# A change to a kernel

A Trainium2 kernel in Tile for eight cores. Each change is traced through the code before it is run; then its result is given, and at the end why.

## The reference

~~~python
import math
import jax
import jax.numpy as jnp
from jax import lax
import numpy as np
D_MODEL = 4096
BATCH = 1
SEQ = 256
DEPTH = 1
HEAD_DIM = 128
N_SB_HEADS = 16
N_DIL_HEADS = 16
SB_WIDTH = N_SB_HEADS * HEAD_DIM
DIL_WIDTH = N_DIL_HEADS * HEAD_DIM
MIX_WIDTH = SB_WIDTH + DIL_WIDTH
SPLIT_SIZES = (SB_WIDTH, SB_WIDTH, SB_WIDTH, SB_WIDTH, DIL_WIDTH, DIL_WIDTH, DIL_WIDTH, DIL_WIDTH)
IN_COLS = sum(SPLIT_SIZES)
SPLIT_POINTS = tuple(sum(SPLIT_SIZES[:i + 1]) for i in range(len(SPLIT_SIZES) - 1))
Q_BLOCK = 128
DIL_PAIRS = ((128, 1), (512, 4), (2048, 16))
ALIBI_MAX_BIAS = 8.0
EPS = 1e-6
kernel_name = 'hybrid_stickbreak_dilated_block'
def rmsnorm(x, g):
    xf = x.astype(jnp.float32)
    y = xf * lax.rsqrt(jnp.mean(xf * xf, axis=-1, keepdims=True) + EPS)
    return (y * g.astype(jnp.float32)).astype(x.dtype)
def split_heads(t, n_heads):
    b, s, _ = t.shape
    return t.reshape(b, s, n_heads, HEAD_DIM).transpose(0, 2, 1, 3)
def head_rmsnorm_merge(y, g):
    b, h, s, d = y.shape
    yf = y.astype(jnp.float32)
    yf = yf * lax.rsqrt(jnp.mean(yf * yf, axis=-1, keepdims=True) + EPS)
    return yf.transpose(0, 2, 1, 3).reshape(b, s, h * d) * g.astype(jnp.float32)
def alibi_slopes(n_heads):
    return jnp.exp2(-ALIBI_MAX_BIAS * jnp.arange(1, n_heads + 1, dtype=jnp.float32) / n_heads)
def stick_breaking_attention(q, k, v):
    b, h, s, d = q.shape
    nb = s // Q_BLOCK
    inv_sqrt_d = 1.0 / math.sqrt(d)
    kf = k.astype(jnp.float32)
    vf = v.astype(jnp.float32)
    qb = q.astype(jnp.float32).reshape(b, h, nb, Q_BLOCK, d).transpose(2, 0, 1, 3, 4)
    k_pos = jnp.arange(s)
    def one_block(args):
        qi, blk = args
        z = jnp.einsum('bhqd,bhkd->bhqk', qi, kf) * inv_sqrt_d
        q_pos = blk * Q_BLOCK + jnp.arange(Q_BLOCK)
        mask = k_pos[None, :] < q_pos[:, None]
        log_beta = jax.nn.log_sigmoid(z)
        log_one_minus = jnp.where(mask, jax.nn.log_sigmoid(-z), 0.0)
        suffix = lax.cumsum(log_one_minus, axis=3, reverse=True) - log_one_minus
        a = jnp.where(mask, jnp.exp(log_beta + suffix), 0.0)
        return jnp.einsum('bhqk,bhkd->bhqd', a, vf)
    out = lax.map(one_block, (qb, jnp.arange(nb)))
    return out.transpose(1, 2, 0, 3, 4).reshape(b, h, s, d)
def dilated_branch(q, k, v, slopes, window, dilation):
    b, h, s, d = q.shape
    n = window // dilation
    L = s // dilation
    Lp = -(-L // n) * n
    nb = Lp // n
    inv_sqrt_d = 1.0 / math.sqrt(d)
    def to_local(t):
        t = t.astype(jnp.float32).reshape(b, h, L, dilation, d).transpose(0, 1, 3, 2, 4)
        t = jnp.pad(t, ((0, 0), (0, 0), (0, 0), (0, Lp - L), (0, 0)))
        return t.reshape(b, h, dilation, nb, n, d)
    def with_prev(t):
        prev = jnp.pad(t, ((0, 0), (0, 0), (0, 0), (1, 0), (0, 0), (0, 0)))[:, :, :, :-1]
        return jnp.concatenate([prev, t], axis=4)
    ql = to_local(q)
    kw = with_prev(to_local(k))
    vw = with_prev(to_local(v))
    qi = jnp.arange(n)[:, None]
    ki = jnp.arange(2 * n)[None, :] - n
    steps = qi - ki
    blk = jnp.arange(nb)[:, None, None]
    valid = (steps >= 0)[None] & (steps <= n)[None] & ((blk * n + ki[None]) >= 0)
    dist = (steps * dilation).astype(jnp.float32)
    sc = jnp.einsum('bhrnqd,bhrnkd->bhrnqk', ql, kw) * inv_sqrt_d
    sc = sc - slopes[None, :, None, None, None, None] * dist
    sc = jnp.where(valid, sc, -jnp.inf)
    m = jnp.max(sc, axis=-1, keepdims=True)
    p = jnp.exp(sc - m)
    den = jnp.sum(p, axis=-1, keepdims=True)
    num = jnp.einsum('bhrnqk,bhrnkd->bhrnqd', p, vw)
    def from_local(t):
        x_dim = t.shape[-1]
        t = t.reshape(b, h, dilation, Lp, x_dim)[:, :, :, :L]
        return t.transpose(0, 1, 3, 2, 4).reshape(b, h, s, x_dim)
    return from_local(num), from_local(den), from_local(m)
def dilated_attention(q, k, v):
    slopes = alibi_slopes(q.shape[1])
    parts = [dilated_branch(q, k, v, slopes, w, r) for (w, r) in DIL_PAIRS]
    m_all = parts[0][2]
    for part in parts[1:]:
        m_all = jnp.maximum(m_all, part[2])
    num = sum(pn * jnp.exp(pm - m_all) for (pn, _, pm) in parts)
    den = sum(pd * jnp.exp(pm - m_all) for (_, pd, pm) in parts)
    return num / den
def setup_float32(seed: int = 0) -> dict:
    key = jax.random.key(0)
    ks = jax.random.split(key, 10)
    x = jax.random.normal(ks[0], (BATCH, SEQ, D_MODEL), jnp.float32)
    c = jax.random.normal(ks[1], (BATCH, D_MODEL), jnp.float32)
    w_ada = jax.random.normal(ks[2], (DEPTH, D_MODEL, 3 * D_MODEL), jnp.float32) * D_MODEL ** -0.5
    b_ada = 0.01 * jax.random.normal(ks[3], (DEPTH, 3 * D_MODEL), jnp.float32)
    g_norm = 1.0 + 0.1 * jax.random.normal(ks[4], (DEPTH, D_MODEL), jnp.float32)
    w_in = jax.random.normal(ks[5], (DEPTH, D_MODEL, IN_COLS), jnp.float32) * D_MODEL ** -0.5
    g_sb = 1.0 + 0.1 * jax.random.normal(ks[6], (DEPTH, SB_WIDTH), jnp.float32)
    g_dil = 1.0 + 0.1 * jax.random.normal(ks[7], (DEPTH, DIL_WIDTH), jnp.float32)
    w_out = jax.random.normal(ks[8], (DEPTH, MIX_WIDTH, D_MODEL), jnp.float32) * MIX_WIDTH ** -0.5
    g_final = 1.0 + 0.1 * jax.random.normal(ks[9], (D_MODEL,), jnp.float32)
    return {'x': x, 'c': c, 'w_ada': w_ada, 'b_ada': b_ada, 'g_norm': g_norm,
            'w_in': w_in, 'g_sb': g_sb, 'g_dil': g_dil, 'w_out': w_out, 'g_final': g_final}
def reference_float32(x, c, w_ada, b_ada, g_norm, w_in, g_sb, g_dil, w_out, g_final):
    cs = jax.nn.silu(c.astype(jnp.float32))
    for layer in range(DEPTH):
        mod = cs @ w_ada[layer].astype(jnp.float32) + b_ada[layer].astype(jnp.float32)
        shift, scale, gate = jnp.split(mod, 3, axis=-1)
        h = rmsnorm(x, g_norm[layer]).astype(jnp.float32) * (1.0 + scale[:, None, :]) + shift[:, None, :]
        proj = jnp.einsum('bsd,de->bse', h.astype(x.dtype), w_in[layer])
        sb_q, sb_k, sb_v, sb_z, dl_q, dl_k, dl_v, dl_z = jnp.split(proj, SPLIT_POINTS, axis=-1)
        y_sb = stick_breaking_attention(split_heads(sb_q, N_SB_HEADS), split_heads(sb_k, N_SB_HEADS),
                                        split_heads(sb_v, N_SB_HEADS))
        y_sb = head_rmsnorm_merge(y_sb, g_sb[layer]) * jax.nn.silu(sb_z.astype(jnp.float32))
        y_dl = dilated_attention(split_heads(dl_q, N_DIL_HEADS), split_heads(dl_k, N_DIL_HEADS),
                                 split_heads(dl_v, N_DIL_HEADS))
        y_dl = head_rmsnorm_merge(y_dl, g_dil[layer]) * jax.nn.silu(dl_z.astype(jnp.float32))
        y = jnp.concatenate([y_sb, y_dl], axis=-1).astype(x.dtype)
        out = jnp.einsum('bse,ed->bsd', y, w_out[layer])
        x = x + (gate[:, None, :] * out.astype(jnp.float32)).astype(x.dtype)
    return rmsnorm(x, g_final)
_drawn_inputs = setup_float32
def setup_float32(seed=0):
    import zlib
    import numpy as np
    out = dict(_drawn_inputs(seed))
    spreads = {}
    factors = {'b_ada': 4.867}
    for name, (base, spread) in spreads.items():
        noise = np.random.default_rng([zlib.crc32(name.encode()), seed]).standard_normal(out[name].shape)
        drawn = base * np.exp(spread * noise) if base else spread * noise
        out[name] = jnp.asarray(drawn.astype(out[name].dtype))
    for name, factor in factors.items():
        out[name] = (out[name] * factor).astype(out[name].dtype)
    return out
def setup_inputs():
    return {k: jnp.asarray(v).astype(jnp.bfloat16) for k, v in setup_float32(0).items()}
def reference(**inputs):
    out = reference_float32(**{k: v.astype(jnp.float32) for k, v in inputs.items()})
    return jax.tree.map(lambda v: v.astype(jnp.bfloat16), out)
~~~

## The kernel

This version passes the check below.

~~~python
import math
import numpy as np
import concourse.bass as bass
from concourse import mybir
from concourse.libnrt import PhysicalAddress, get_dma_mask_from_physical, logical_to_physical_core_id
NCORES = 8
D = 4096
S = 256
KT = D // 128
EPS = 1e-6
F32 = mybir.dt.float32
BF16 = mybir.dt.bfloat16
AF = mybir.ActivationFunctionType
ALU = mybir.AluOpType
GROUP = [list(range(NCORES))]
AXES = ("core_a", "core_b", "hbm")
def input_shard_spec():
    return {
        "g_sb": (None, AXES),
        "g_dil": (None, AXES),
        "w_out": (None, None, AXES),
        "g_final": (AXES,),
    }
def _constants():
    import ml_dtypes
    i = np.arange(128)
    ident = np.eye(128)
    ntri = -(i[:, None] >= i[None, :]).astype(np.float64)
    nones = -np.ones((128, 128))
    mean = np.full((128, 128), 1.0 / 128)
    neg = np.where(i[:, None] >= i[None, :], -1e30, 0.0)
    return np.concatenate([ident, ntri, nones, mean, neg], axis=1).astype(ml_dtypes.bfloat16)
def _dilated_bias():
    slopes = 2.0 ** (-8.0 * np.arange(1, 17) / 16)
    q = np.arange(S)[:, None]
    k = np.arange(S)[None, :]
    dist = q - k
    mult = ((dist >= 0) & (dist <= 128)).astype(int)
    for r in (4, 16):
        mult = mult + ((dist >= 0) & (dist % r == 0))
    logm = np.where(mult > 0, np.log(np.maximum(mult, 1)), 0.0)
    out = np.zeros((NCORES, 128, 2, 384), np.float32)
    for h in range(16):
        b = np.where(mult > 0, -slopes[h] * dist + logm, -1e30)
        out[h // 2, :, h % 2, 0:128] = b[0:128, 0:128]
        out[h // 2, :, h % 2, 128:384] = b[128:256, :]
    return out.reshape(NCORES, 128, 768)
def kernel(tc, ins, outs):
    nc = tc.nc
    out = outs[0]
    x, c, w_ada, b_ada = ins["x"], ins["c"], ins["w_ada"], ins["b_ada"]
    g_norm, w_in, g_sb, g_dil = ins["g_norm"], ins["w_in"], ins["g_sb"], ins["g_dil"]
    w_out, g_final = ins["w_out"], ins["g_final"]
    const_d = nc.inline_tensor(_constants(), name="const_bf")
    bias_d = nc.inline_tensor(_dilated_bias(), name="dil_bias")
    with (
        tc.sbuf_pool(name="const", bufs=1) as cp,
        tc.sbuf_pool(name="wts", bufs=21) as wp,
        tc.sbuf_pool(name="work", bufs=2) as wk,
        tc.psum_pool(name="pj", bufs=3) as pj,
        tc.psum_pool(name="pa", bufs=2) as pa,
        tc.psum_pool(name="pm", bufs=3) as pm,
    ):
        nc.scalar.preload_act_table_set("natural_log_exp_and_others")
        xr = cp.tile([128, 2, D], BF16, name="xr")
        def load_x(eng, rt, lo):
            eng.dma_start(out=xr[:, rt, lo:lo + 2048], in_=x[0, rt * 128:(rt + 1) * 128, lo:lo + 2048])
        crow = cp.tile([32, 128], BF16, name="crow")
        nc.sync.dma_start(out=crow[:], in_=c[0, :].rearrange("(a b) -> a b", b=128))
        cst = cp.tile([128, 640], BF16, name="cst")
        nc.sync.dma_start(out=cst[:], in_=const_d[:, :])
        load_x(nc.scalar, 0, 0)
        load_x(nc.scalar, 0, 2048)
        load_x(nc.sync, 1, 0)
        load_x(nc.sync, 1, 2048)
        pid_s = nc.sync.partition_id()
        pid_g = nc.gpsimd.partition_id()
        ident, ntri = cst[:, 0:128], cst[:, 128:256]
        nones, mean, neg = cst[:, 256:384], cst[:, 384:512], cst[:, 512:640]
        vec = cp.tile([108, 128], BF16, name="vec")
        bias = cp.tile([128, 768], F32, name="bias")
        nc.gpsimd.dma_start(out=vec[0:64, :], in_=b_ada[0, 0:8192].rearrange("(a b) -> a b", b=128))
        nc.gpsimd.dma_start(out=vec[64:96, :], in_=g_norm[0, :].rearrange("(a b) -> a b", b=128))
        nc.gpsimd.dma_start(out=vec[96:98, :], in_=g_sb[0, :].rearrange("(a b) -> a b", b=128))
        nc.gpsimd.dma_start(out=vec[98:100, :], in_=g_dil[0, :].rearrange("(a b) -> a b", b=128))
        nc.gpsimd.dma_start(out=vec[104:108, :], in_=g_final[:].rearrange("(a b) -> a b", b=128))
        nc.gpsimd.dma_start(
            out=vec[100:104, :],
            in_=b_ada[0, bass.ds(pid_g * 512 + 8192, 512)].rearrange("(a b) -> a b", b=128),
        )
        def late_loads():
            nc.sync.dma_start(out=bias[:], in_=bias_d[bass.ds(pid_s, 1), :, :].rearrange("a p f -> (a p) f"))
        xs = cp.tile([128, 2, 512], BF16, name="xs")
        ones32 = cp.tile([128, 1], F32, name="ones32")
        nc.vector.memset(ones32[:], 1.0)
        ones_col = cp.tile([128, 1], BF16, name="ones_col")
        nc.vector.memset(ones_col[:], 1.0)
        eps = cp.tile([128, 1], F32, name="eps")
        nc.vector.memset(eps[:], EPS)
        warm = cp.tile([128, 1], F32, name="warm")
        nc.scalar.activation(out=warm[:], in_=eps[:], func=AF.Ln)
        stream = []
        def wload(src, name, pieces=1):
            t = wp.tile([128, 8 * 256], BF16, name=name, tag="w")
            w = t[:].rearrange("p (k f) -> p k f", f=src.shape[-1])
            n = src.shape[1] // pieces
            for i in range(0, src.shape[1], n):
                d = nc.sync.dma_start(out=w[:, i:i + n, :], in_=src[:, i:i + n, :])
                depth = 3 if pieces == 1 else 4
                if len(stream) >= depth:
                    tc.add_manual_dep(
                        d.ins, stream[-depth].ins.name,
                        mybir.DependencyInfo(mybir.DependencyClass.Sync, mybir.DependencyReason.DATA),
                        reason="bounded DMA queue",
                    )
                stream.append(d)
            return w
        mod_off = (pid_s >> 2) * (D - 1024) + pid_s * 256
        def load_mod(quarter, q4):
            return wload(
                w_ada[0, q4 * 1024:(q4 + 1) * 1024, bass.ds(mod_off + quarter * 1024, 256)].rearrange(
                    "(k p) f -> p k f", p=128
                ), f"ada{quarter}{q4}",
            )
        def load_gate(q8):
            return wload(
                w_ada[0, q8 * 512:(q8 + 1) * 512, bass.ds(pid_s * 512 + 2 * D, 512)].rearrange(
                    "(k p) f -> p k f", p=128
                ), f"gate{q8}", 2,
            )
        def load_in(group, q4, pieces=1):
            return wload(
                w_in[0, q4 * 1024:(q4 + 1) * 1024, bass.ds(pid_s * 256 + group * 2048, 256)].rearrange(
                    "(k p) f -> p k f", p=128
                ), f"win{group}{q4}", pieces,
            )
        def load_out(q8):
            return wload(
                w_out[0, q8 * 512:(q8 + 1) * 512, :].rearrange("(k p) f -> p k f", p=128), f"wout{q8}", 2,
            )
        order = tc.manual_schedule(engines={mybir.EngineType.PE, mybir.EngineType.Activation, mybir.EngineType.DVE, mybir.EngineType.Pool})
        order.__enter__()
        cs = cp.tile([128, 32], BF16, name="cs")
        csf = cp.tile([128, 32], F32, name="csf")
        ident32 = cp.tile([128, 128], F32, name="ident32")
        order_in = (1, 0, 2, 3, 5, 4, 7, 6)
        win, wmod = {}, {}
        for q4 in range(4):
            wmod[0, q4] = load_mod(0, q4)
        sq = cp.tile([128, D], BF16, name="sq", tag="ys")
        sq2 = cp.tile([128, 1024], BF16, name="sq2", tag="yd")
        ss = cp.tile([128, 2, 6], F32, name="ss")
        rs = cp.tile([128, 2], F32, name="rs")
        diag = cp.tile([128, 2, 128], BF16, name="diag")
        hT = cp.tile([128, KT, S], BF16, name="hT", tag="hT")
        def squares_act(rt, i, lo, n):
            nc.scalar.activation(
                out=sq[:, 0:n], in_=xr[:, rt, lo:lo + n], func=AF.Square, accum_out=ss[:, rt, i:i + 1]
            )
        def squares_dve(rt, i, lo, n):
            return nc.vector.tensor_tensor_reduce(
                out=sq2[:, 0:n], in0=xr[:, rt, lo:lo + n], in1=xr[:, rt, lo:lo + n], scale=1.0, scalar=0.0,
                op0=ALU.mult, op1=ALU.add, accum_out=ss[:, rt, i:i + 1],
            )
        def rms(rt, n):
            r1 = rs[:, rt:rt + 1]
            nc.vector.tensor_reduce(out=r1, in_=ss[:, rt, 0:n], axis=mybir.AxisListType.X, op=ALU.add)
            nc.scalar.activation(out=r1, in_=r1, func=AF.Ln, scale=1.0 / D, bias=eps[:])
            nc.scalar.activation(out=r1, in_=r1, func=AF.Exp, scale=-0.5)
            nc.vector.tensor_scalar(out=diag[:, rt, :], in0=ident, scalar1=r1, scalar2=None, op0=ALU.mult)
        def transpose_x(rt, g):
            pool, tag = ((pa, "a"), (pj, "j"))[g % 2]
            tp = pool.tile([128, 4, 128], F32, name="tp", tag=tag)
            for j in range(4):
                kt = g * 4 + j
                nc.tensor.matmul(
                    tp[:, j, :], lhsT=xr[:, rt, kt * 128:(kt + 1) * 128], rhs=diag[:, rt, :],
                    start=(j == 0), stop=True, skip_group_check=True,
                )
            return tp
        def keep_x(rt, g, tp, on_act):
            dst = hT[:, g * 4:(g + 1) * 4, rt * 128:(rt + 1) * 128]
            if on_act:
                nc.scalar.copy(out=dst, in_=tp[:])
            else:
                nc.vector.tensor_copy(out=dst, in_=tp[:])
        def matvec(ps, nb, kt, w, first, last):
            n = w.shape[1]
            for k in range(n):
                for b in range(nb):
                    nc.tensor.matmul(
                        ps[:, b:b + 1], lhsT=w[:, k, b * 128:(b + 1) * 128], rhs=cs[:, kt + k:kt + k + 1],
                        start=(first and k == 0 and b == 0), stop=(last and k == n - 1), skip_group_check=True,
                    )
        mod_ps = {}
        sent = []
        def mod_chunks(quarter, chunks):
            if 0 in chunks:
                mod_ps[quarter] = pm.tile([128, 2], F32, name="modps", tag="m")
            for i in chunks:
                matvec(mod_ps[quarter], 2, i * 8, wmod[quarter, i], i == 0, i == 3)
        def mac(acc, w, kt, ks):
            for k in ks:
                s1 = csf[:, kt + k:kt + k + 1]
                if kt + k == mac_first[0]:
                    nc.vector.tensor_scalar(out=acc[:], in0=w[:, k, :], scalar1=s1, scalar2=None, op0=ALU.mult)
                else:
                    nc.vector.scalar_tensor_tensor(
                        out=acc[:], in0=w[:, k, :], scalar=s1, in1=acc[:], op0=ALU.mult, op1=ALU.add
                    )
        mac_first = [16]
        def mac_sum(ps, acc, nb):
            for b in range(nb):
                nc.tensor.matmul(
                    ps[:, b:b + 1], lhsT=acc[:, b * 128:(b + 1) * 128], rhs=ones32[:],
                    start=False, stop=True, skip_group_check=True,
                )
        def mod_send(quarter):
            mcol = cp.tile([128, 2], F32, name="mcol")
            sent.append(nc.vector.tensor_copy(out=mcol[:], in_=mod_ps[quarter][:]))
            mall = cp.tile([128, 8, 2], F32, name="mall")
            with tc.collective(replica_groups=GROUP, shared_outs=[mall[:]], sems=1) as cc:
                inc = cc.remote_dma_broadcast_einops(
                    mall[:], mcol[:], remote_sem=cc.sems[0], repeat="R p c -> S p R c"
                )
                cc.wait_inc(cc.sems[0], inc, acquire=[mall[:]])
            return mall
        def mod_cols(quarter, mall):
            m = mall[:].rearrange("p r c -> p (r c)")
            lo, hi = quarter * 8, quarter * 8 + 8
            sh = cp.tile([128, 8], F32, name="sh")
            sc = cp.tile([128, 8], F32, name="sc")
            nc.vector.tensor_tensor(out=sc[:], in0=m[:, 8:16], in1=cols[:, 64 + lo:64 + hi], op=ALU.mult)
            nc.vector.tensor_tensor(out=sh[:], in0=m[:, 0:8], in1=cols[:, lo:hi], op=ALU.add)
            nc.vector.tensor_tensor(out=sc[:], in0=sc[:], in1=g1[:, lo:hi], op=ALU.add)
            return sc, sh
        def mod_tile(dst, src, s1, s2, on_act):
            if on_act:
                nc.scalar.activation(out=dst, in_=src, func=AF.Identity, scale=s1, bias=s2)
            else:
                nc.vector.tensor_scalar(
                    out=dst, in0=src, scalar1=s1, scalar2=s2, op0=ALU.mult, op1=ALU.add
                )
        def mod_apply(quarter, mall):
            sc, sh = mod_cols(quarter, mall)
            for i in range(8):
                h = hT[:, quarter * 8 + i, :]
                mod_tile(h, h, sc[:, i:i + 1], sh[:, i:i + 1], i % 3 == 2)
        def proj(group, quarter, between=None):
            ps = pj.tile([128, 2, 256], F32, name="psj", tag="j")
            w = win[group, quarter]
            for k in range(8):
                if k == 4 and between is not None:
                    between()
                kt = quarter * 8 + k
                for t in range(2):
                    sl = slice(t * 128, (t + 1) * 128)
                    if group % 4 == 2:
                        nc.tensor.matmul(ps[:, t, :], lhsT=hT[:, kt, sl], rhs=w[:, k, :],
                                         start=(k == 0 and t == 0), stop=(k == 7), skip_group_check=True)
                    else:
                        nc.tensor.matmul(ps[:, t, :], lhsT=w[:, k, sl], rhs=hT[:, kt, :],
                                         start=(k == 0 and t == 0), stop=(k == 7), skip_group_check=True)
            return ps
        inv = 1.0 / math.sqrt(128.0)
        accs = cp.tile([128, 8, 2, 256], F32, name="accs")
        acc = {g: accs[:, g, :, :] for g in range(8)}
        def accumulate(group, quarter, out=None, between=None):
            ps = proj(group, quarter, between)
            scale = inv if group % 4 == 0 else 1.0
            if quarter == 0:
                nc.scalar.mul(out=acc[group], in_=ps[:], mul=scale)
            else:
                out = acc[group] if out is None else out
                nc.vector.scalar_tensor_tensor(
                    out=out, in0=ps[:], scalar=scale, in1=acc[group], op0=ALU.mult, op1=ALU.add
                )
        def kqv(group, name, between=None):
            t = wk.tile([128, 2, S], BF16, name=name)
            accumulate(group, 3, t[:], between)
            return t
        def silu_log(group):
            na = wk.tile([128, 2, S], F32, name="na")
            nc.scalar.activation(out=na[:], in_=acc[group], func=AF.Abs)
            nc.scalar.activation(out=na[:], in_=na[:], func=AF.Exp, scale=-1.0)
            nc.scalar.activation(out=na[:], in_=na[:], func=AF.Ln, bias=1.0)
            return na
        def silu_exp(group, na):
            nc.vector.scalar_tensor_tensor(
                out=na[:], in0=acc[group], scalar=0.0, in1=na[:], op0=ALU.min, op1=ALU.subtract
            )
            nc.scalar.activation(out=na[:], in_=na[:], func=AF.Exp)
        def silu_gain(group, gcol, na):
            z = acc[group]
            for h in range(2):
                nc.vector.scalar_tensor_tensor(
                    out=na[:, h, :], in0=z[:, h, :], scalar=gcol[:, h:h + 1], in1=na[:, h, :],
                    op0=ALU.mult, op1=ALU.mult,
                )
        def attend(probs, v):
            yps = pm.tile([128, 2, S], F32, name="yps", tag="m")
            for h in range(2):
                a = probs[h]
                nc.tensor.matmul(
                    yps[:, h, :], lhsT=v[:, 0, h * 128:(h + 1) * 128], rhs=a[:, 0:256],
                    start=(h == 0), stop=False, skip_group_check=True,
                )
                nc.tensor.matmul(
                    yps[:, h, 128:256], lhsT=v[:, 1, h * 128:(h + 1) * 128], rhs=a[:, 256:384],
                    start=False, stop=True, skip_group_check=True,
                )
            y2 = wk.tile([128, 2, S], BF16, name="y2")
            nc.scalar.activation(out=y2[:], in_=yps[:], func=AF.Square)
            return yps, y2
        def head_rstd(yps, y2, gain):
            msp = pm.tile([128, 2, S], F32, name="msp", tag="m")
            nc.tensor.matmul(
                msp[:].rearrange("p a b -> p (a b)"), lhsT=mean, rhs=y2[:].rearrange("p a b -> p (a b)"),
                start=True, stop=True,
            )
            nc.vector.tensor_tensor(out=gain[:], in0=yps[:], in1=gain[:], op=ALU.mult)
            rstd = wk.tile([128, 2, S], F32, name="rstd")
            nc.scalar.activation(out=rstd[:], in_=msp[:], func=AF.Ln, bias=eps[:])
            nc.scalar.activation(out=rstd[:], in_=rstd[:], func=AF.Exp, scale=-0.5)
            return rstd
        def exchange(gain, rstd, yT, every):
            nc.vector.tensor_tensor(out=yT[:], in0=gain[:], in1=rstd[:], op=ALU.mult)
            with tc.collective(replica_groups=GROUP, shared_outs=[every[:]], sems=1) as cc:
                inc = cc.remote_dma_broadcast_einops(
                    every[:], yT[:].rearrange("p h s -> p (h s)"), remote_sem=cc.sems[0],
                    repeat="R p f -> S p R f",
                )
                cc.wait_inc(cc.sems[0], inc, acquire=[every[:]])
        def mm(o, l, r, first=False):
            nc.tensor.matmul(o, lhsT=l, rhs=r, start=first, stop=True, skip_group_check=True)
        def sb_scores(kT, qT):
            zs, sps = [], []
            for h in range(2):
                z = pa.tile([128, 384], F32, name="z", tag="a")
                mm(z[:, 0:256], kT[:, h, 0:128], qT[:, h, :], True)
                mm(z[:, 256:384], kT[:, h, 128:256], qT[:, h, 128:256])
                mm(z[:, 0:128], ident, neg)
                mm(z[:, 256:384], ident, neg)
                zs.append(z)
            es = [wk.tile([128, 384], F32, name="e") for _ in range(2)]
            for h in range(2):
                nc.scalar.activation(out=es[h][:], in_=zs[h][:], func=AF.Abs)
            for h in range(2):
                nc.scalar.activation(out=es[h][:], in_=es[h][:], func=AF.Exp, scale=-1.0)
            for h in range(2):
                nc.scalar.activation(out=es[h][:], in_=es[h][:], func=AF.Ln, bias=1.0)
                sp = wk.tile([128, 384], BF16, name="sp")
                nc.vector.scalar_tensor_tensor(
                    out=sp[:], in0=zs[h][:], scalar=0.0, in1=es[h][:], op0=ALU.max, op1=ALU.add
                )
                sps.append(sp)
            return zs, sps
        def sb_probs(zs, sps):
            probs = []
            for z, sp in zip(zs, sps):
                mm(z[:, 0:256], ntri, sp[:, 0:256])
                mm(z[:, 128:256], nones, sp[:, 256:384])
                mm(z[:, 256:384], ntri, sp[:, 256:384])
                a = wk.tile([128, 384], BF16, name="a")
                nc.scalar.activation(out=a[:], in_=z[:], func=AF.Exp)
                probs.append(a)
            return probs
        parts = ((0, 128), (128, 384))
        def dil_scores(kT, qT):
            zs = []
            for h in range(2):
                z = pa.tile([128, 384], F32, name="zd", tag="a")
                mm(z[:, 0:128], qT[:, h, 0:128], kT[:, h, 0:128], True)
                mm(z[:, 128:384], qT[:, h, 128:256], kT[:, h, :])
                zs.append(z)
            return zs
        def dil_exp(z, h):
            s = wk.tile([128, 384], F32, name="s")
            nc.vector.tensor_tensor(out=s[:], in0=z[:], in1=bias[:, h * 384:(h + 1) * 384], op=ALU.add)
            m = wk.tile([128, 2], F32, name="m")
            p = wk.tile([128, 384], BF16, name="p")
            den = wk.tile([128, 2], F32, name="den")
            for t, (lo, hi) in enumerate(parts):
                nc.vector.tensor_reduce(
                    out=m[:, t:t + 1], in_=s[:, lo:hi], axis=mybir.AxisListType.X, op=ALU.max, negate=True
                )
                nc.scalar.activation(
                    out=p[:, lo:hi], in_=s[:, lo:hi], func=AF.Exp, bias=m[:, t:t + 1],
                    accum_out=den[:, t:t + 1],
                )
            return p, den
        def dil_divide(p, den):
            nc.vector.reciprocal(out=den[:], in_=den[:])
            for t, (lo, hi) in enumerate(parts):
                nc.vector.tensor_scalar(
                    out=p[:, lo:hi], in0=p[:, lo:hi], scalar1=den[:, t:t + 1], scalar2=None, op0=ALU.mult
                )
        def dil_probs(ps):
            probs = []
            for p in ps:
                pT = pa.tile([128, 384], BF16, name="pT", tag="a")
                for b in range(3):
                    nc.tensor.transpose(
                        out=pT[:, b * 128:(b + 1) * 128], in_=p[:, b * 128:(b + 1) * 128], identity=ident
                    )
                a = wk.tile([128, 384], BF16, name="a")
                nc.vector.tensor_copy(out=a[:], in_=pT[:])
                probs.append(a)
            return probs
        cps = pm.tile([128, 32], BF16, name="cps", tag="m")
        nc.tensor.transpose(out=cps[:], in_=crow[:], identity=cst[0:32, 0:32])
        ce = cp.tile([128, 32], F32, name="ce")
        nc.scalar.activation(out=ce[:], in_=cps[:], func=AF.Exp, scale=-1.0)
        nc.vector.tensor_scalar(out=ce[:], in0=ce[:], scalar1=1.0, scalar2=None, op0=ALU.add)
        nc.vector.reciprocal(out=ce[:], in_=ce[:])
        nc.vector.tensor_tensor(out=cs[:], in0=cps[:], in1=ce[:], op=ALU.mult)
        nc.vector.tensor_copy(out=csf[:], in_=cs[:])
        nc.vector.tensor_copy(out=ident32[:], in_=ident)
        def squares(rt, i):
            squares_act(rt, 2 * i, i * 2048, 1088)
            squares_dve(rt, 2 * i + 1, i * 2048 + 1088, 960)
        def turn(rt, g):
            for i in range(g, g + 2):
                keep_x(rt, i, transpose_x(rt, i), i % 2 == 1)
        squares(0, 0)
        squares(0, 1)
        rms(0, 4)
        squares(1, 0)
        turn(0, 0)
        squares(1, 1)
        rms(1, 4)
        mod_chunks(0, range(0, 1))
        turn(0, 2)
        turn(1, 0)
        mod_chunks(0, range(1, 2))
        turn(0, 4)
        mod_chunks(0, range(2, 3))
        turn(0, 6)
        mod_chunks(0, range(3, 4))
        mall = mod_send(0)
        turn(1, 2)
        nc.gpsimd.tensor_copy(out=xs[:, 0, :], in_=xr[:, 0, bass.ds(pid_g * 512, 512)])
        nc.gpsimd.tensor_copy(out=xs[:, 1, :], in_=xr[:, 1, bass.ds(pid_g * 512, 512)])
        for q in range(4):
            for i, group in enumerate(order_in):
                win[group, q] = load_in(group, q, 2 if q == 0 and i == 1 else 1)
                if q == 0 and i == 1:
                    tc.add_manual_dep(
                        stream[-1].ins, sent[0].ins.name,
                        mybir.DependencyInfo(mybir.DependencyClass.Sync, mybir.DependencyReason.DATA),
                        reason="the first exchange goes ahead of the weights",
                    )
                if 1 <= i <= 4 and q < 3:
                    wmod[q + 1, i - 1] = load_mod(q + 1, i - 1)
        late_loads()
        wouts = [load_out(q8) for q8 in range(4)]
        gates = [load_gate(q8) for q8 in range(6)]
        wouts += [load_out(q8) for q8 in range(4, 8)]
        gates += [load_gate(q8) for q8 in range(6, 8)]
        vps = pm.tile([128, 108], BF16, name="vps", tag="m")
        nc.tensor.transpose(out=vps[:], in_=vec[:], identity=cst[0:108, 0:108])
        cols = cp.tile([128, 108], F32, name="cols")
        nc.vector.tensor_copy(out=cols[:], in_=vps[:])
        g1 = cp.tile([128, 32], F32, name="g1")
        nc.vector.scalar_tensor_tensor(
            out=g1[:], in0=cols[:, 32:64], scalar=1.0, in1=cols[:, 64:96], op0=ALU.add, op1=ALU.mult
        )
        mod_apply(0, mall)
        malls = []
        gdiag = cp.tile([128, 4, 128], BF16, name="gdiag")
        xsT = cp.tile([128, 4, S], BF16, name="xsT")
        for q in range(3):
            mids = {5: (3, 4)}
            ends = {2: (0, 1), 3: (1, 2), 4: (2, 3)}
            for i, group in enumerate(order_in):
                def between(i=i):
                    if i in mids:
                        mod_chunks(q + 1, range(*mids[i]))
                        malls.append(mod_send(q + 1))
                    if i == 7:
                        mod_apply(q + 1, malls.pop())
                accumulate(group, q, between=between)
                if q == 0 and i < 2:
                    turn(1, 4 + 2 * i)
                if q == 1 and i == 1:
                    xps = pa.tile([128, 4, S], BF16, name="xps", tag="a")
                    for b in range(4):
                        for t in range(2):
                            nc.tensor.transpose(
                                out=xps[:, b, t * 128:(t + 1) * 128], in_=xs[:, t, b * 128:(b + 1) * 128],
                                identity=ident,
                            )
                    nc.scalar.copy(out=xsT[:], in_=xps[:])
                    for b in range(4):
                        nc.vector.tensor_scalar(
                            out=gdiag[:, b, :], in0=ident, scalar1=cols[:, 104 + b:105 + b], scalar2=None,
                            op0=ALU.mult,
                        )
                if i in ends:
                    mod_chunks(q + 1, range(*ends[i]))
        yT_s = cp.tile([128, 2, S], BF16, name="yT_s")
        yT_d = cp.tile([128, 2, S], BF16, name="yT_d")
        ys = cp.tile([128, 8, 512], BF16, name="ys", tag="ys")
        yd = cp.tile([128, 8, 512], BF16, name="yd")
        kT = kqv(1, "kT")
        qT = kqv(0, "qT")
        sc_s = []
        v = kqv(2, "v", lambda: sc_s.extend(sb_scores(kT, qT)))
        accumulate(3, 3)
        probs = sb_probs(*sc_s)
        gain = silu_log(3)
        kTd = kqv(5, "kT")
        yps, y2 = attend(probs, v)
        silu_exp(3, gain)
        rstd = []
        silu_gain(3, cols[:, 96:98], gain)
        qTd = kqv(4, "qT", lambda: rstd.append(head_rstd(yps, y2, gain)))
        exchange(gain, rstd[0], yT_s, ys)
        soft = []
        def overlap():
            zs = dil_scores(kTd, qTd)
            for h in range(2):
                soft.append(dil_exp(zs[h], h))
        accumulate(7, 3, between=overlap)
        for p, den in soft:
            dil_divide(p, den)
        v = kqv(6, "v")
        gain = silu_log(7)
        probs = dil_probs([p for p, _ in soft])
        ops = [pj.tile([128, 2, S], F32, name=f"ops{i}", tag="j") for i in range(2)]
        gps = pj.tile([128, 4], F32, name="gps", tag="j")
        def gate_chunks(chunks):
            for q8 in chunks:
                matvec(gps, 4, q8 * 4, gates[q8], q8 == 0, False)
        def project_out(q8):
            src = ys if q8 < 4 else yd
            for k in range(4):
                R, h = (q8 % 4) * 2 + k // 2, k % 2
                for b in range(4):
                    nc.tensor.matmul(
                        ops[b // 2][:, b % 2, :], lhsT=wouts[q8][:, k, b * 128:(b + 1) * 128],
                        rhs=src[:, R, h * S:(h + 1) * S], start=(q8 == 0 and k == 0 and b % 2 == 0),
                        stop=(q8 == 7 and k == 3), skip_group_check=True,
                    )
        yps, y2 = attend(probs, v)
        silu_exp(7, gain)
        silu_gain(7, cols[:, 98:100], gain)
        gate_chunks(range(0, 1))
        project_out(0)
        rstd = head_rstd(yps, y2, gain)
        exchange(gain, rstd, yT_d, yd)
        gacc = cp.tile([128, 512], F32, name="gacc")
        for q8 in (4, 5):
            mac(gacc, gates[q8], q8 * 4, range(4))
        for q8 in range(1, 4):
            project_out(q8)
            gate_chunks(range(q8, q8 + 1))
        for q8 in range(4, 8):
            project_out(q8)
            if q8 == 5:
                mac_sum(gps, gacc, 4)
            if q8 == 6:
                gate_chunks(range(6, 7))
        gate_chunks(range(7, 8))
        gate = cp.tile([128, 4], F32, name="gate")
        nc.vector.tensor_tensor(out=gate[:], in0=gps[:], in1=cols[:, 100:104], op=ALU.add)
        both = cp.tile([128, 2, 8, 257], F32, name="got", tag="hT")
        nc.gpsimd.memset(both[:], 0.0)
        gots = [both[:, t, :, :] for t in range(2)]
        pays = []
        for t in range(2):
            pay = cp.tile([128, 257], F32, name=f"pay{t}")
            x1 = wk.tile([128, 4, 128], BF16, name="x1")
            junk = wk.tile([128, 4, 128], BF16, name="junk")
            pss = pm.tile([128, 1], F32, name="pss", tag="m")
            tsl = slice(t * 128, (t + 1) * 128)
            for i in range(2):
                xp = pa.tile([128, 2, 128], F32, name="xp", tag="a")
                for b in (2 * i, 2 * i + 1):
                    nc.vector.scalar_tensor_tensor(
                        out=x1[:, b, :], in0=ops[i][:, b % 2, tsl], scalar=gate[:, b:b + 1], in1=xsT[:, b, tsl],
                        op0=ALU.mult, op1=ALU.add,
                    )
                    nc.tensor.matmul(
                        xp[:, b % 2, :], lhsT=x1[:, b, :], rhs=gdiag[:, b, :], start=(b % 2 == 0), stop=True,
                        skip_group_check=True,
                    )
                blk = slice(2 * i, 2 * i + 2)
                nc.scalar.activation(out=junk[:, blk, :], in_=x1[:, blk, :], func=AF.Square)
                for b in (2 * i, 2 * i + 1):
                    nc.tensor.matmul(
                        pss[:], lhsT=junk[:, b, :], rhs=ones_col[:], start=(b == 0), stop=(b == 3),
                        skip_group_check=True,
                    )
                dst = pay[:, i * 128:(i + 1) * 128].bitcast(BF16)
                if i == 0:
                    nc.scalar.copy(out=dst, in_=xp[:].rearrange("p b c -> p (b c)"))
                else:
                    nc.vector.tensor_copy(out=dst, in_=xp[:].rearrange("p b c -> p (b c)"))
            nc.vector.tensor_copy(out=pay[:, 256:257], in_=pss[:])
            pays.append(pay)
        order.__exit__(None, None, None)
        with tc.collective(replica_groups=GROUP, shared_outs=[both[:]], sems=2) as cc:
            for arm in tc.SwitchCoreId([mybir.EngineType.Pool], n=128):
                rank = arm.logical % 8
                base = arm.logical - rank
                if rank == 0:
                    cc.wait_entry_barrier(synchronizes=[both[:]])
                    n = sum(
                        bin(get_dma_mask_from_physical(
                            logical_to_physical_core_id(base + r), arm.pa.phys)).count("1")
                        for r in range(1, 8)
                    )
                    for t in range(2):
                        nc.gpsimd.tensor_copy(out=gots[t][:, 0, :], in_=pays[t][:])
                        cc.wait_inc(cc.sems[t], n, acquire=[gots[t]])
                else:
                    dst = PhysicalAddress.from_phys(logical_to_physical_core_id(base), node_id=arm.node_id_4)
                    for t in range(2):
                        cc.remote_dma(
                            gots[t][:, rank, :], pays[t][:], remote_sem=cc.sems[t],
                            pid=dst.pnc, routing_id=dst.rid,
                            dma_engine_mask=get_dma_mask_from_physical(arm.pa.phys, dst.phys),
                        )
        with tc.manual_schedule():
            for t in range(2):
                got = gots[t]
                rf = cp.tile([128, 1], F32, name=f"rf{t}")
                nc.vector.tensor_reduce(
                    out=rf[:], in_=got[:, :, 256:257].rearrange("p r o -> p (r o)"),
                    axis=mybir.AxisListType.X, op=ALU.add,
                )
                nc.scalar.activation(out=rf[:], in_=rf[:], func=AF.Ln, scale=1.0 / D, bias=eps[:])
                nc.scalar.activation(out=rf[:], in_=rf[:], func=AF.Exp, scale=-0.5)
                lo, hi = got[:, 0:6, 0:256].bitcast(BF16), got[:, 6:8, 0:256].bitcast(BF16)
                nc.vector.tensor_scalar(out=lo, in0=lo, scalar1=rf[:], scalar2=None, op0=ALU.mult)
                nc.scalar.mul(out=hi, in_=hi, mul=rf[:])
                with tc.If(pid_s == 0):
                    nc.sync.dma_start(
                        out=out[0, t * 128:(t + 1) * 128, :].rearrange("p (r f) -> p r f", r=8),
                        in_=got[:, :, 0:256].bitcast(BF16),
                    )
~~~

## The check

Each version is built for the chip and then run in the instruction-level simulator with its race detector on. The run must end, and the outputs must be finite and agree with the reference within bounds. A version can fail by a data race, a semaphore race, a deadlock, NaN or inf, wrong values, a read of memory that it has not written, or a refusal by the build. The simulator fills memory that was never written with NaN and refuses most reads of bytes that still belong to an earlier tile. Tile gives a tile its slot at its first write; tiles of one tag take their slots in the order in which the code first writes them, while other ready work may be reordered; a deadlock over slots is found when the kernel is built.

## Change 1, to the kernel above

~~~diff
--- before.py
+++ after.py
@@ -30,21 +30,16 @@
     mean = np.full((128, 128), 1.0 / 128)
     neg = np.where(i[:, None] >= i[None, :], -1e30, 0.0)
     return np.concatenate([ident, ntri, nones, mean, neg], axis=1).astype(ml_dtypes.bfloat16)
-def _dilated_bias():
-    slopes = 2.0 ** (-8.0 * np.arange(1, 17) / 16)
-    q = np.arange(S)[:, None]
-    k = np.arange(S)[None, :]
-    dist = q - k
+def _key_counts():
+    import ml_dtypes
+    dist = np.arange(S)[:, None] - np.arange(S)[None, :]
     mult = ((dist >= 0) & (dist <= 128)).astype(int)
     for r in (4, 16):
         mult = mult + ((dist >= 0) & (dist % r == 0))
-    logm = np.where(mult > 0, np.log(np.maximum(mult, 1)), 0.0)
-    out = np.zeros((NCORES, 128, 2, 384), np.float32)
-    for h in range(16):
-        b = np.where(mult > 0, -slopes[h] * dist + logm, -1e30)
-        out[h // 2, :, h % 2, 0:128] = b[0:128, 0:128]
-        out[h // 2, :, h % 2, 128:384] = b[128:256, :]
-    return out.reshape(NCORES, 128, 768)
+    return np.concatenate([mult[0:128, 0:128], mult[128:256]], axis=1).astype(ml_dtypes.bfloat16)
+def _slopes():
+    s = -(2.0 ** (-8.0 * np.arange(1, 17) / 16)).astype(np.float32)
+    return np.ascontiguousarray(np.broadcast_to(s.reshape(NCORES, 1, 2), (NCORES, 128, 2)))
 def kernel(tc, ins, outs):
     nc = tc.nc
     out = outs[0]
@@ -52,7 +47,8 @@
     g_norm, w_in, g_sb, g_dil = ins["g_norm"], ins["w_in"], ins["g_sb"], ins["g_dil"]
     w_out, g_final = ins["w_out"], ins["g_final"]
     const_d = nc.inline_tensor(_constants(), name="const_bf")
-    bias_d = nc.inline_tensor(_dilated_bias(), name="dil_bias")
+    count_d = nc.inline_tensor(_key_counts(), name="key_counts")
+    slope_d = nc.inline_tensor(_slopes(), name="slopes")
     with (
         tc.sbuf_pool(name="const", bufs=1) as cp,
         tc.sbuf_pool(name="wts", bufs=21) as wp,
@@ -79,6 +75,10 @@
         nones, mean, neg = cst[:, 256:384], cst[:, 384:512], cst[:, 512:640]
         vec = cp.tile([108, 128], BF16, name="vec")
         bias = cp.tile([128, 768], F32, name="bias")
+        count = cp.tile([128, 384], BF16, name="count")
+        slope = cp.tile([128, 2], F32, name="slope")
+        dist = cp.tile([128, 384], F32, name="dist")
+        base = cp.tile([128, 384], F32, name="base")
         nc.gpsimd.dma_start(out=vec[0:64, :], in_=b_ada[0, 0:8192].rearrange("(a b) -> a b", b=128))
         nc.gpsimd.dma_start(out=vec[64:96, :], in_=g_norm[0, :].rearrange("(a b) -> a b", b=128))
         nc.gpsimd.dma_start(out=vec[96:98, :], in_=g_sb[0, :].rearrange("(a b) -> a b", b=128))
@@ -88,8 +88,11 @@
             out=vec[100:104, :],
             in_=b_ada[0, bass.ds(pid_g * 512 + 8192, 512)].rearrange("(a b) -> a b", b=128),
         )
+        nc.gpsimd.dma_start(out=slope[:], in_=slope_d[bass.ds(pid_g, 1), :, :].rearrange("a p f -> (a p) f"))
+        nc.gpsimd.iota(dist[:, 0:128], [[-1, 128]], base=0, channel_multiplier=1, allow_small_or_imprecise_dtypes=True)
+        nc.gpsimd.iota(dist[:, 128:384], [[-1, 256]], base=128, channel_multiplier=1, allow_small_or_imprecise_dtypes=True)
         def late_loads():
-            nc.sync.dma_start(out=bias[:], in_=bias_d[bass.ds(pid_s, 1), :, :].rearrange("a p f -> (a p) f"))
+            nc.sync.dma_start(out=count[:], in_=count_d[:, :])
         xs = cp.tile([128, 2, 512], BF16, name="xs")
         ones32 = cp.tile([128, 1], F32, name="ones32")
         nc.vector.memset(ones32[:], 1.0)
@@ -435,10 +438,10 @@
         mod_chunks(0, range(1, 2))
         turn(0, 4)
         mod_chunks(0, range(2, 3))
-        turn(0, 6)
         mod_chunks(0, range(3, 4))
         mall = mod_send(0)
-        turn(1, 2)
+        turn(0, 6)
+        late = [transpose_x(1, g) for g in (2, 3)]
         nc.gpsimd.tensor_copy(out=xs[:, 0, :], in_=xr[:, 0, bass.ds(pid_g * 512, 512)])
         nc.gpsimd.tensor_copy(out=xs[:, 1, :], in_=xr[:, 1, bass.ds(pid_g * 512, 512)])
         for q in range(4):
@@ -452,7 +455,8 @@
                     )
                 if 1 <= i <= 4 and q < 3:
                     wmod[q + 1, i - 1] = load_mod(q + 1, i - 1)
-        late_loads()
+            if q == 0:
+                late_loads()
         wouts = [load_out(q8) for q8 in range(4)]
         gates = [load_gate(q8) for q8 in range(6)]
         wouts += [load_out(q8) for q8 in range(4, 8)]
@@ -465,7 +469,16 @@
         nc.vector.scalar_tensor_tensor(
             out=g1[:], in0=cols[:, 32:64], scalar=1.0, in1=cols[:, 64:96], op0=ALU.add, op1=ALU.mult
         )
+        spin = pm.tile([128, 512], F32, name="spin", tag="m")
+        def spins(n):
+            for i in range(n):
+                nc.tensor.matmul(
+                    spin[:], lhsT=ident, rhs=cst[:, 0:512], start=True, stop=True, skip_group_check=True
+                )
+        spins(2)
         mod_apply(0, mall)
+        keep_x(1, 2, late[0], False)
+        keep_x(1, 3, late[1], True)
         malls = []
         gdiag = cp.tile([128, 4, 128], BF16, name="gdiag")
         xsT = cp.tile([128, 4, S], BF16, name="xsT")
@@ -482,6 +495,19 @@
                 accumulate(group, q, between=between)
                 if q == 0 and i < 2:
                     turn(1, 4 + 2 * i)
+                if q == 2 and i == 0:
+                    nc.gpsimd.tensor_scalar(out=base[:], in0=count[:], scalar1=1.0, scalar2=None, op0=ALU.max)
+                    nc.scalar.activation(out=base[:], in_=base[:], func=AF.Ln)
+                    out_of = bias[:, 0:384]
+                    nc.gpsimd.tensor_scalar(
+                        out=out_of, in0=count[:], scalar1=0.0, scalar2=-1e30, op0=ALU.is_equal, op1=ALU.mult
+                    )
+                    nc.gpsimd.tensor_tensor(out=base[:], in0=base[:], in1=out_of, op=ALU.add)
+                if q == 2 and i in (3, 4):
+                    nc.vector.scalar_tensor_tensor(
+                        out=bias[:, (i - 3) * 384:(i - 2) * 384], in0=dist[:], scalar=slope[:, i - 3:i - 2],
+                        in1=base[:], op0=ALU.mult, op1=ALU.add,
+                    )
                 if q == 1 and i == 1:
                     xps = pa.tile([128, 4, S], BF16, name="xps", tag="a")
                     for b in range(4):
@@ -532,9 +558,9 @@
         def gate_chunks(chunks):
             for q8 in chunks:
                 matvec(gps, 4, q8 * 4, gates[q8], q8 == 0, False)
-        def project_out(q8):
+        def project_out(q8, ks=range(4)):
             src = ys if q8 < 4 else yd
-            for k in range(4):
+            for k in ks:
                 R, h = (q8 % 4) * 2 + k // 2, k % 2
                 for b in range(4):
                     nc.tensor.matmul(
@@ -542,19 +568,22 @@
                         rhs=src[:, R, h * S:(h + 1) * S], start=(q8 == 0 and k == 0 and b % 2 == 0),
                         stop=(q8 == 7 and k == 3), skip_group_check=True,
                     )
+        warm_ps = pm.tile([128, 512], F32, name="warm_ps", tag="m")
+        for i in range(2):
+            nc.tensor.matmul(warm_ps[:], lhsT=ident, rhs=cst[:, 0:512], start=True, stop=True, skip_group_check=True)
         yps, y2 = attend(probs, v)
         silu_exp(7, gain)
         silu_gain(7, cols[:, 98:100], gain)
-        gate_chunks(range(0, 1))
-        project_out(0)
+        project_out(0, range(0, 2))
         rstd = head_rstd(yps, y2, gain)
+        project_out(0, range(2, 4))
         exchange(gain, rstd, yT_d, yd)
         gacc = cp.tile([128, 512], F32, name="gacc")
         for q8 in (4, 5):
             mac(gacc, gates[q8], q8 * 4, range(4))
         for q8 in range(1, 4):
             project_out(q8)
-            gate_chunks(range(q8, q8 + 1))
+            gate_chunks(range(0, 2) if q8 == 1 else range(q8, q8 + 1))
         for q8 in range(4, 8):
             project_out(q8)
             if q8 == 5:
@@ -565,7 +594,7 @@
         gate = cp.tile([128, 4], F32, name="gate")
         nc.vector.tensor_tensor(out=gate[:], in0=gps[:], in1=cols[:, 100:104], op=ALU.add)
         both = cp.tile([128, 2, 8, 257], F32, name="got", tag="hT")
-        nc.gpsimd.memset(both[:], 0.0)
+        nc.gpsimd.memset(both[:], 1.0)
         gots = [both[:, t, :, :] for t in range(2)]
         pays = []
         for t in range(2):
@@ -597,7 +626,9 @@
                     nc.scalar.copy(out=dst, in_=xp[:].rearrange("p b c -> p (b c)"))
                 else:
                     nc.vector.tensor_copy(out=dst, in_=xp[:].rearrange("p b c -> p (b c)"))
-            nc.vector.tensor_copy(out=pay[:, 256:257], in_=pss[:])
+            nc.vector.tensor_scalar(
+                out=pay[:, 256:257], in0=pss[:], scalar1=1.0 / D, scalar2=EPS / NCORES, op0=ALU.mult, op1=ALU.add
+            )
             pays.append(pay)
         order.__exit__(None, None, None)
         with tc.collective(replica_groups=GROUP, shared_outs=[both[:]], sems=2) as cc:
@@ -630,13 +661,18 @@
                     out=rf[:], in_=got[:, :, 256:257].rearrange("p r o -> p (r o)"),
                     axis=mybir.AxisListType.X, op=ALU.add,
                 )
-                nc.scalar.activation(out=rf[:], in_=rf[:], func=AF.Ln, scale=1.0 / D, bias=eps[:])
+                nc.scalar.activation(out=rf[:], in_=rf[:], func=AF.Ln)
                 nc.scalar.activation(out=rf[:], in_=rf[:], func=AF.Exp, scale=-0.5)
-                lo, hi = got[:, 0:6, 0:256].bitcast(BF16), got[:, 6:8, 0:256].bitcast(BF16)
-                nc.vector.tensor_scalar(out=lo, in0=lo, scalar1=rf[:], scalar2=None, op0=ALU.mult)
-                nc.scalar.mul(out=hi, in_=hi, mul=rf[:])
-                with tc.If(pid_s == 0):
-                    nc.sync.dma_start(
-                        out=out[0, t * 128:(t + 1) * 128, :].rearrange("p (r f) -> p r f", r=8),
-                        in_=got[:, :, 0:256].bitcast(BF16),
-                    )
+                for half in range(2):
+                    lo, hi = half * 4, half * 4 + 3
+                    a, b = got[:, lo:hi, 0:256].bitcast(BF16), got[:, hi:hi + 1, 0:256].bitcast(BF16)
+                    nc.vector.tensor_scalar(out=a, in0=a, scalar1=rf[:], scalar2=None, op0=ALU.mult)
+                    nc.scalar.mul(out=b, in_=b, mul=rf[:])
+            with tc.If(pid_s == 0):
+                for t in range(2):
+                    for half in range(2):
+                        lo, hi = half * 4, half * 4 + 4
+                        nc.sync.dma_start(
+                            out=out[0, t * 128:(t + 1) * 128, lo * 512:hi * 512].rearrange("p (r f) -> p r f", r=4),
+                            in_=gots[t][:, lo:hi, 0:256].bitcast(BF16),
+                        )
~~~

### Trace

1. Hunks in order.
   - Host: `_dilated_bias` is replaced by `_key_counts` ([128,384] bf16) and `_slopes` ([8,128,2] fp32).
   - New SBUF tiles: `count`, `slope`, `dist`, `base`. New Pool work: a `slope` DMA and two `iota`s. `late_loads` now fetches `count` and moves to the end of trip q=0.
   - `mod_send(0)` goes ahead of `turn(0, 6)`. The transposes of `turn(1, 2)` become `late`, copied out after `mod_apply(0, mall)`.
   - `spin` and `warm_ps` are new tiles on PSUM tag "m".
   - `bias` is built on chip at q=2, i=0, 3, 4.
   - `project_out(0)` is split, and gate chunk 0 moves to q8==1.
   - The memset value becomes 1.0, the mean and eps move into `pay`, and the tail is cut into halves with four stores.

2. Host tables. `mult[0:128, 0:128]` and `mult[128:256]` join into 128+256 = 384 columns, the old layout. Counts run from 0 to 3, exact in bf16. `s.reshape(NCORES, 1, 2)` gives core c the heads 2c and 2c+1, matching the old `out[h // 2, :, h % 2]`. The sign is inside `s`.

3. `dist`. The first iota gives p - j for j in 0..127; the second gives 128 + p - j for j in 0..255. At p=0 the second starts at 128 and ends at -127, which is q - k for q=128. Pool writes its own partitions of SBUF fp32; the Trainium skill assigns `iota` to GPSIMD. `slope` is written by a Pool-queue DMA indexed with `pid_g`, the register of that engine.

4. Are the bias values right? For count 2: max(2,1)=2, then `AF.Ln` gives ln 2; `is_equal` gives 0, times -1e30 gives zero; the sum is ln 2. For count 0: ln 1 = 0, plus 1·(-1e30). Then `dist * slope + base` gives -slope·dist + ln(mult), or about -1e30. The old formula is reproduced. A noncausal negative dist adds at most a couple of hundred, invisible beside 1e30. Every row has count 3 on its diagonal, so the maximum is finite.

5. Order on `bias` and `base`. Pool writes `base`, ACT rewrites it, Pool writes scratch `bias[:, 0:384]`, then Pool adds it in. At i=3 DVE overwrites `bias[:, 0:384]`, after the Pool read of it; at i=4 it writes columns 384:768. All are tile accesses, so the dependencies (including the write after read) get semaphores. `dil_exp` reads both halves only in `overlap`, long after. All operands are in SBUF, so Pool never touches PSUM.

6. Can Pool block forever on `count`? Its DMA follows the q=0 loads: 4 `wmod[0]` + 8 `win` + 4 `wmod[1]` = 16 tiles against 21 slots, so no release is needed before it. The one gated load waits for `sent[0]`, the `mcol` copy, which needs only `wmod[0, 0..3]`, all queued earlier. Closed.

7. `base` is rebound by `base = arm.logical - rank`. Is the tile used after that? Its last use is the i=4 instruction, already traced; no nested function reads the name. `slope`, `dist` and `late` have no clash, and `.count("1")` is a string method.

8. First turn region. Tag "a" (2 banks) takes g=6 of rt 0, then late g=2; tag "j" (3) takes g=7, then late g=3. Both late tiles stay live across `vps`, `spins` and `mod_apply(0)`. Does PE need those banks before the copies? The next tag "j" tile is `psj` of group 1, for which a third bank exists; the next tag "a" tile is `turn(1, 4)` after `accumulate`. DVE reaches `keep_x(1, 2, late[0], False)` after `mod_apply`, which waits on the exchange and not on later PE work. No cycle.

9. Are hT bytes ready? `mod_apply(0)` needs kt 0..7 for both row tiles: `turn(0,0)` and `turn(1,0)` are retained. Quarter 1 is applied in `between` at q=0, i=7 and needs kt 8..15: rt 0 from `turn(0, 2)`, rt 1 from the late copies. Quarters 2 and 3 use `turn(0,4)`, `turn(0,6)`, `turn(1,4)`, `turn(1,6)`. All are written before being read.

10. Tag "m", 3 banks: `cps`, `modps` 0, `vps`, then `spin`. The fourth needs `cps`, last read by the `cs` multiply, before all this. Later `modps` tiles reuse banks whose readers are earlier in order. `spin` has only PE writes, so its bank frees after the second matmul. Its output is 512 fp32 = 2048 bytes, one bank; operands are written bf16 constants. `warm_ps` comes after the stick-breaking `yps` and `msp`, read by earlier DVE and ACT work; the dilated `yps` and `msp` can follow.

11. Output accumulation. `start` is still raised only at q8=0, k=0, b=0 and b=2, one per `ops` bank. k=2,3 of q8=0 run after `head_rstd`, whose matmul targets a different bank, so no bits of `ops` are cleared. `gps` gets chunk 0 with start first, then 1, 2, 3, `mac_sum` (4, 5), 6, 7: complete. `gates[0]` is held longer, but it is tile 52 of 64; with 21 slots the last tiles, 43 to 63, need no slot from one another. The load queue cannot stall on it.

12. Space. Approximate sums per partition: const 83,870, weights 21·4096 = 86,016, work 31,264, so 201,150 bytes. New: 768 + 8 + 1536 + 1536 = 3,848, giving 204,998 against about 212,800. Padding of small tiles is a few hundred bytes, leaving over 5 KiB.

13. Tail statistic. `pay[:, 256:257]` = pss/4096 + 1e-6/8; eight ranks sum to mean + 1e-6, so `Ln` without bias equals the old form. Could a core other than 0 take Ln of 0? The memset of 1.0 makes the sum 8 there. On core 0 all eight rank slots are written over 257 columns before the waits let the reduce run; `acquire=[gots[t]]` is unchanged. Elsewhere 1.0 read as bf16 pairs is 0 and 1, finite.

14. Halves: half 0 scales ranks 0:3 on DVE and 3:4 on ACT; half 1 does 4:7 and 7:8. Every rank is scaled once. Stores take columns 0:2048 and 2048:4096 as [128,4,512], the source [128,4,512] bf16. They follow both row tiles' scaling as tile reads, with four disjoint destinations.

15. Weighing. No fault is found. The riskiest new access is the Pool scratch in `bias[:, 0:384]`, later overwritten by DVE; tracked tile dependencies and the i=3 `scalar_tensor_tensor` placed after the Pool add close it. Remaining doubt lies in builder rules on Pool operations such as `is_equal`, on which the Trainium skill does not say. The forecast is a pass.

Verdict before the run: it passes the check (chance of passing: 87 in 100).

### Result

The version passed the check.

## Why change 1 passed

A near version produced NaN or inf:

~~~text
concourse.bass_interp.WorkerFailure: Worker process crashed during simulation: 3 (exit code 1), 4 (exit code 1), 6 (exit code 1), 7 (exit code 1)
Worker 3 raised bass_rust.NonfiniteError: dt.float32@rf0_2118_set:[[1, 128], [1, 1]]_acted has 128 nonfinite elements, 100%
(The other workers' errors are in this exception's `raised`, and on stderr.)
~~~

From that version to this one:

~~~diff
--- before.py
+++ after.py
@@ -595,5 +595,5 @@
         nc.vector.tensor_tensor(out=gate[:], in0=gps[:], in1=cols[:, 100:104], op=ALU.add)
         both = cp.tile([128, 2, 8, 257], F32, name="got", tag="hT")
-        nc.gpsimd.memset(both[:], 0.0)
+        nc.gpsimd.memset(both[:], 1.0)
         gots = [both[:, t, :, :] for t in range(2)]
         pays = []
~~~

The place that could most easily have broken is the tail on the seven cores that receive nothing. Only the `rank == 0` arm calls `cc.wait_inc` and copies its own `pays`, but every core runs the final `tensor_reduce` and both activations; only the store is under `tc.If(pid_s == 0)`. On the other cores `got[:, :, 256:257]` therefore still holds the memset value.

The change moved eps into each payload (`scalar2=EPS / NCORES`) and left `func=AF.Ln` with no bias. `nc.gpsimd.memset(both[:], 1.0)` keeps this right: eight slots sum to 8, and Ln and Exp stay finite. On core 0 the eight payloads carry one whole eps.

The near version differs only in `memset(both[:], 0.0)`. There the sum is 0 and Ln of 0 is not finite. The message shows it: `rf0` has 128 nonfinite elements, 100%, on worker 3. Workers 3, 4, 6 and 7 crashed; worker 1 is not among them.

The earlier kernel also had the zero fill, and `bias=eps[:]` protected it there. The rule comes from the code and the message: the simulator rejects a nonfinite intermediate even on a core whose result is never stored. On a chip that value would likely be discarded (not run).

The trace in hindsight. Step 13 decided it: it asked whether a core other than 0 could take Ln of 0 and closed that with the memset of 1.0 and the sum of 8, the very line by which the near version differs. Recounted: 83,870 + 86,016 + 31,264 = 201,150, plus 3,848 gives 204,998; 16 tiles precede the `count` load; `gates[0]` is tile 52 of 64 counted from 0. Step 15 named the Pool scratch in `bias` as the riskiest access, while the near version broke at the place of step 13. The pass settles the open doubt of step 15: the builder accepts `is_equal` on Pool here. No step rested on left-out lines.

To carry over. When eps moves out of a Ln into data that only one core receives, check what every other core feeds that Ln: here the fill value of the receive buffer must keep the sum above zero.
